# Weight-split schedule of the second block's mixing windows and output projection, with the starting group of the output projection widened

A Trainium2 kernel in raw Bass, reviewed for correctness before it was run.

## The reference

~~~python
import math
import jax, jax.numpy as jnp
from jax import lax
import numpy as np
D_MODEL = 1024
BATCH = 1
SEQ = 512
DEPTH = 1
N_Q_HEADS = 8
N_KV_HEADS = 2
HEAD_DIM = 64
Q_GROUP = N_Q_HEADS // N_KV_HEADS
ATTN_WIDTH = N_Q_HEADS * HEAD_DIM
KV_WIDTH = N_KV_HEADS * HEAD_DIM
WINDOW = 128
BLOCK = 128
N_BUCKETS = 32
MAX_DISTANCE = 128
NEG_INF = -1e30
SSM_WIDTH = D_MODEL // 2
SSM_GROUP = 16
SSM_GROUPS = SSM_WIDTH // SSM_GROUP
SSM_STATE = 64
DT_MIN = 1e-3
DT_MAX = 1e-1
N_BRANCHES = 2
D_FF = 4 * D_MODEL
IN_WIDTH = ATTN_WIDTH + 2 * KV_WIDTH + SSM_WIDTH + N_BRANCHES * D_MODEL
SPLITS = (ATTN_WIDTH, ATTN_WIDTH + KV_WIDTH, ATTN_WIDTH + 2 * KV_WIDTH,
          ATTN_WIDTH + 2 * KV_WIDTH + SSM_WIDTH, ATTN_WIDTH + 2 * KV_WIDTH + SSM_WIDTH + D_MODEL)
RMS_EPS = 1e-6
def rmsnorm(x, g):
    xf = x.astype(jnp.float32)
    y = xf * lax.rsqrt(jnp.mean(xf * xf, axis=-1, keepdims=True) + RMS_EPS)
    return (y * g.astype(jnp.float32)).astype(x.dtype)
def t5_causal_bucket(dist):
    max_exact = N_BUCKETS // 2
    d = jnp.maximum(dist, 0)
    df = jnp.maximum(d, 1).astype(jnp.float32)
    large = max_exact + (jnp.log(df / max_exact) / math.log(MAX_DISTANCE / max_exact)
                         * (N_BUCKETS - max_exact)).astype(jnp.int32)
    large = jnp.minimum(large, N_BUCKETS - 1)
    return jnp.where(d < max_exact, d, large)
def sliding_window_attention(q, k, v, sinks, rel_bias):
    B, L = q.shape[0], q.shape[1]
    nb = L // BLOCK
    qb = q.reshape(B, nb, BLOCK, N_KV_HEADS, Q_GROUP, HEAD_DIM)
    def band(t):
        tb = t.reshape(B, nb, BLOCK, N_KV_HEADS, HEAD_DIM)
        prev = jnp.pad(tb, ((0, 0), (1, 0), (0, 0), (0, 0), (0, 0)))[:, :-1]
        return jnp.concatenate([prev, tb], axis=2)
    kb, vb = band(k), band(v)
    logits = jnp.einsum('bnqkgd,bnskd->bnkgqs', qb, kb,
                        preferred_element_type=jnp.float32) * (HEAD_DIM ** -0.5)
    qi = jnp.arange(BLOCK)[:, None]
    kj = jnp.arange(2 * BLOCK)[None, :]
    dist = qi + BLOCK - kj
    band_ok = (dist >= 0) & (dist < WINDOW)
    key_pos = jnp.arange(nb)[:, None] * BLOCK - BLOCK + jnp.arange(2 * BLOCK)[None, :]
    mask = band_ok[None] & (key_pos >= 0)[:, None, :]
    bias = rel_bias.astype(jnp.float32)[t5_causal_bucket(dist)]
    bias = jnp.transpose(bias, (2, 0, 1)).reshape(N_KV_HEADS, Q_GROUP, BLOCK, 2 * BLOCK)
    logits = jnp.where(mask[None, :, None, None], logits + bias[None, None], NEG_INF)
    s = sinks.astype(jnp.float32).reshape(1, 1, N_KV_HEADS, Q_GROUP, 1, 1)
    m = jnp.maximum(jnp.max(logits, axis=-1, keepdims=True), s)
    p = jnp.exp(logits - m)
    denom = jnp.sum(p, axis=-1, keepdims=True) + jnp.exp(s - m)
    probs = (p / denom).astype(v.dtype)
    out = jnp.einsum('bnkgqs,bnskd->bnqkgd', probs, vb)
    return out.reshape(B, L, ATTN_WIDTH)
def s5_ssm(u, lam_re, lam_im, log_dt, b_re, b_im, c_re, c_im, d_skip):
    B, L = u.shape[0], u.shape[1]
    uf = u.astype(jnp.float32).reshape(B, L, SSM_GROUPS, SSM_GROUP)
    dt = jnp.exp(log_dt.astype(jnp.float32))[:, None]
    lr = lam_re.astype(jnp.float32)
    li = lam_im.astype(jnp.float32)
    mag = jnp.exp(lr * dt)
    ab_re = mag * jnp.cos(li * dt)
    ab_im = mag * jnp.sin(li * dt)
    nr = ab_re - 1.0
    den = lr * lr + li * li
    f_re = (nr * lr + ab_im * li) / den
    f_im = (ab_im * lr - nr * li) / den
    br = b_re.astype(jnp.float32)
    bi = b_im.astype(jnp.float32)
    bb_re = f_re[..., None] * br - f_im[..., None] * bi
    bb_im = f_re[..., None] * bi + f_im[..., None] * br
    bu_re = jnp.einsum('blgc,gpc->blgp', uf, bb_re)
    bu_im = jnp.einsum('blgc,gpc->blgp', uf, bb_im)
    a_re = jnp.broadcast_to(ab_re, bu_re.shape)
    a_im = jnp.broadcast_to(ab_im, bu_im.shape)
    def combine(e1, e2):
        a1r, a1i, b1r, b1i = e1
        a2r, a2i, b2r, b2i = e2
        return (a2r * a1r - a2i * a1i,
                a2r * a1i + a2i * a1r,
                a2r * b1r - a2i * b1i + b2r,
                a2r * b1i + a2i * b1r + b2i)
    _, _, h_re, h_im = lax.associative_scan(combine, (a_re, a_im, bu_re, bu_im), axis=1)
    y = (jnp.einsum('blgp,gcp->blgc', h_re, c_re.astype(jnp.float32))
         - jnp.einsum('blgp,gcp->blgc', h_im, c_im.astype(jnp.float32)))
    y = y + d_skip.astype(jnp.float32).reshape(SSM_GROUPS, SSM_GROUP) * uf
    return y.reshape(B, L, SSM_WIDTH).astype(u.dtype)
def first_inputs(seed: int = 0) -> dict:
    key = jax.random.key(seed)
    ks = jax.random.split(key, 24)
    f32 = jnp.float32
    nrm = lambda k, shape, scale: jax.random.normal(k, shape, f32) * scale
    n_idx = jnp.arange(SSM_STATE, dtype=f32)
    return {
        "x": jax.random.normal(ks[0], (BATCH, SEQ, D_MODEL), f32),
        "norm_mix_pre": 1.0 + nrm(ks[1], (DEPTH, D_MODEL), 0.05),
        "norm_mix_post": 1.0 + nrm(ks[2], (DEPTH, D_MODEL), 0.05),
        "norm_mlp_pre": 1.0 + nrm(ks[3], (DEPTH, D_MODEL), 0.05),
        "norm_mlp_post": 1.0 + nrm(ks[4], (DEPTH, D_MODEL), 0.05),
        "w_in": nrm(ks[5], (DEPTH, D_MODEL, IN_WIDTH), D_MODEL ** -0.5),
        "rel_bias": nrm(ks[6], (N_BUCKETS, N_Q_HEADS), 0.5),
        "sinks": nrm(ks[7], (DEPTH, N_Q_HEADS), 0.5),
        "lam_re": -0.5 + nrm(ks[8], (DEPTH, SSM_GROUPS, SSM_STATE), 0.02),
        "lam_im": math.pi * n_idx + nrm(ks[9], (DEPTH, SSM_GROUPS, SSM_STATE), 0.02),
        "log_dt": jax.random.uniform(ks[10], (DEPTH, SSM_GROUPS), f32,
                                     math.log(DT_MIN), math.log(DT_MAX)),
        "b_re": nrm(ks[11], (DEPTH, SSM_GROUPS, SSM_STATE, SSM_GROUP), SSM_GROUP ** -0.5),
        "b_im": nrm(ks[12], (DEPTH, SSM_GROUPS, SSM_STATE, SSM_GROUP), SSM_GROUP ** -0.5),
        "c_re": nrm(ks[13], (DEPTH, SSM_GROUPS, SSM_GROUP, SSM_STATE), SSM_STATE ** -0.5),
        "c_im": nrm(ks[14], (DEPTH, SSM_GROUPS, SSM_GROUP, SSM_STATE), SSM_STATE ** -0.5),
        "d_skip": nrm(ks[15], (DEPTH, SSM_WIDTH), 1.0),
        "w_glu": nrm(ks[16], (DEPTH, SSM_WIDTH, SSM_WIDTH), SSM_WIDTH ** -0.5),
        "w_attn_branch": nrm(ks[17], (DEPTH, ATTN_WIDTH, D_MODEL), ATTN_WIDTH ** -0.5),
        "w_ssm_branch": nrm(ks[18], (DEPTH, SSM_WIDTH, D_MODEL), SSM_WIDTH ** -0.5),
        "w_out": nrm(ks[19], (DEPTH, D_MODEL, D_MODEL), D_MODEL ** -0.5),
        "w_ff_in": nrm(ks[20], (DEPTH, D_MODEL, D_FF), D_MODEL ** -0.5),
        "w_ff_out": nrm(ks[21], (DEPTH, D_FF, D_MODEL), D_FF ** -0.5),
    }
def first_block(x, norm_mix_pre, norm_mix_post, norm_mlp_pre, norm_mlp_post, w_in, rel_bias,
              sinks, lam_re, lam_im, log_dt, b_re, b_im, c_re, c_im, d_skip, w_glu,
              w_attn_branch, w_ssm_branch, w_out, w_ff_in, w_ff_out):
    B, L = x.shape[0], x.shape[1]
    for l in range(DEPTH):
        h = rmsnorm(x, norm_mix_pre[l])
        proj = h @ w_in[l]
        q, k, v, u, g_attn, g_ssm = jnp.split(proj, SPLITS, axis=-1)
        q = q.reshape(B, L, N_Q_HEADS, HEAD_DIM)
        k = k.reshape(B, L, N_KV_HEADS, HEAD_DIM)
        v = v.reshape(B, L, N_KV_HEADS, HEAD_DIM)
        y_attn = sliding_window_attention(q, k, v, sinks[l], rel_bias) @ w_attn_branch[l]
        z = jax.nn.gelu(s5_ssm(u, lam_re[l], lam_im[l], log_dt[l], b_re[l], b_im[l],
                               c_re[l], c_im[l], d_skip[l]))
        z = z * jax.nn.sigmoid(z @ w_glu[l])
        y_ssm = z @ w_ssm_branch[l]
        merged = jax.nn.sigmoid(g_attn) * y_attn + jax.nn.sigmoid(g_ssm) * y_ssm
        x = x + rmsnorm(merged @ w_out[l], norm_mix_post[l])
        h = rmsnorm(x, norm_mlp_pre[l])
        f = jnp.square(jax.nn.relu(h @ w_ff_in[l])) @ w_ff_out[l]
        x = x + rmsnorm(f, norm_mlp_post[l])
    return x
LRU_WIDTH = D_MODEL
LRU_HEADS = 16
LRU_BLOCK = LRU_WIDTH // LRU_HEADS
CONV_WIDTH = 4
CONV_LEFT = 2
RGLRU_C = 8.0
N_DIR = 2
N_HEADS = 16
N_KV_HEADS_2 = 4
GROUP = N_HEADS // N_KV_HEADS_2
D_FF_2 = ((8 * D_MODEL // 3 + 255) // 256) * 256
N_BRANCH = 2
Q_W = N_HEADS * HEAD_DIM
KV_W = N_KV_HEADS_2 * HEAD_DIM
IN_W = 2 * LRU_WIDTH + Q_W + 2 * KV_W + N_BRANCH * D_MODEL
EPS = 1e-6
NEG_INF_2 = -1e30
def rmsnorm_2(x, g):
    xf = x.astype(jnp.float32)
    y = xf * lax.rsqrt(jnp.mean(xf * xf, axis=-1, keepdims=True) + EPS)
    return (y * g.astype(jnp.float32)).astype(x.dtype)
def centred_depthwise_conv(u, w, b):
    s = u.shape[1]
    up = jnp.pad(u, ((0, 0), (CONV_LEFT, CONV_WIDTH - 1 - CONV_LEFT), (0, 0)))
    out = up[:, 0:s] * w[0]
    for k in range(1, CONV_WIDTH):
        out = out + up[:, k:k + s] * w[k]
    return out + b
def _linear_combine(left, right):
    a1, b1 = left
    a2, b2 = right
    return a1 * a2, a2 * b1 + b2
def rg_lru(u, lam, wa, ba, wx, bx, reverse):
    bsz, s, c = u.shape
    ub = u.reshape(bsz, s, LRU_HEADS, LRU_BLOCK)
    r = jax.nn.sigmoid(jnp.einsum("bshi,hij->bshj", ub, wa.astype(jnp.float32)).reshape(bsz, s, c) + ba.astype(jnp.float32))
    i = jax.nn.sigmoid(jnp.einsum("bshi,hij->bshj", ub, wx.astype(jnp.float32)).reshape(bsz, s, c) + bx.astype(jnp.float32))
    log_a = -RGLRU_C * r * jax.nn.softplus(-lam.astype(jnp.float32))
    a = jnp.exp(log_a)
    beta = jnp.sqrt(jnp.maximum(-jnp.expm1(2.0 * log_a), 0.0))
    _, h = lax.associative_scan(_linear_combine, (a, beta * (i * u)), axis=1, reverse=reverse)
    return h
def banded_alibi_sink_attention(q, k, v, sink):
    bsz, s = q.shape[0], q.shape[1]
    nb = s // BLOCK
    qb = (q.astype(jnp.float32) * (HEAD_DIM ** -0.5)).reshape(bsz, nb, BLOCK, N_KV_HEADS_2, GROUP, HEAD_DIM)
    def key_blocks(t):
        tp = jnp.pad(t.astype(jnp.float32), ((0, 0), (BLOCK, BLOCK), (0, 0), (0, 0)))
        tp = tp.reshape(bsz, nb + 2, BLOCK, N_KV_HEADS_2, HEAD_DIM)
        return jnp.concatenate([tp[:, j:j + nb] for j in range(3)], axis=2)
    kb = key_blocks(k)
    vb = key_blocks(v)
    scores = jnp.einsum("bnqkgd,bnskd->bnkgqs", qb, kb)
    q_loc = jnp.arange(BLOCK)
    k_loc = jnp.arange(3 * BLOCK)
    dist = q_loc[:, None] + BLOCK - k_loc[None, :]
    kpos = jnp.arange(nb)[:, None] * BLOCK - BLOCK + k_loc[None, :]
    valid = (jnp.abs(dist) <= WINDOW)[None] & ((kpos >= 0) & (kpos < s))[:, None, :]
    slopes = jnp.exp2(-8.0 * (jnp.arange(N_HEADS, dtype=jnp.float32) + 1.0) / N_HEADS)
    alibi = -slopes.reshape(N_KV_HEADS_2, GROUP, 1, 1) * jnp.abs(dist).astype(jnp.float32)
    scores = jnp.where(valid[None, :, None, None], scores + alibi, NEG_INF_2)
    sink_l = sink.astype(jnp.float32).reshape(1, 1, N_KV_HEADS_2, GROUP, 1, 1)
    m = jnp.maximum(jnp.max(scores, axis=-1, keepdims=True), sink_l)
    p = jnp.exp(scores - m)
    denom = jnp.sum(p, axis=-1, keepdims=True) + jnp.exp(sink_l - m)
    o = jnp.einsum("bnkgqs,bnskd->bnqkgd", p / denom, vb)
    return o.reshape(bsz, s, Q_W)
def second_inputs(seed: int = 0) -> dict:
    key = jax.random.key(seed)
    ks = jax.random.split(key, 20)
    f32 = jnp.float32
    x = jax.random.normal(ks[0], (BATCH, SEQ, D_MODEL), f32)
    norm_mix_g = 1.0 + 0.05 * jax.random.normal(ks[1], (DEPTH, D_MODEL), f32)
    w_in = jax.random.normal(ks[2], (DEPTH, D_MODEL, IN_W), f32) * D_MODEL ** -0.5
    b_gate = 0.01 * jax.random.normal(ks[3], (DEPTH, N_BRANCH * D_MODEL), f32)
    conv_w = jax.random.normal(ks[4], (DEPTH, CONV_WIDTH, LRU_WIDTH), f32) * CONV_WIDTH ** -0.5
    conv_b = 0.01 * jax.random.normal(ks[5], (DEPTH, LRU_WIDTH), f32)
    u = jax.random.uniform(ks[6], (DEPTH, N_DIR, LRU_WIDTH), f32, minval=0.9, maxval=0.999)
    p = u ** (1.0 / RGLRU_C)
    lru_lambda = jnp.log(p) - jnp.log1p(-p)
    lru_wa = jax.random.normal(ks[7], (DEPTH, N_DIR, LRU_HEADS, LRU_BLOCK, LRU_BLOCK), f32) * LRU_BLOCK ** -0.5
    lru_ba = 0.01 * jax.random.normal(ks[8], (DEPTH, N_DIR, LRU_WIDTH), f32)
    lru_wx = jax.random.normal(ks[9], (DEPTH, N_DIR, LRU_HEADS, LRU_BLOCK, LRU_BLOCK), f32) * LRU_BLOCK ** -0.5
    lru_bx = 0.01 * jax.random.normal(ks[10], (DEPTH, N_DIR, LRU_WIDTH), f32)
    attn_sink = 0.5 * jax.random.normal(ks[11], (DEPTH, N_HEADS), f32)
    w_out = jax.random.normal(ks[12], (DEPTH, D_MODEL, D_MODEL), f32) * D_MODEL ** -0.5
    norm_ffn_g = 1.0 + 0.05 * jax.random.normal(ks[13], (DEPTH, D_MODEL), f32)
    w_ffn_in = jax.random.normal(ks[14], (DEPTH, D_MODEL, 2 * D_FF_2), f32) * D_MODEL ** -0.5
    w_ffn_out = jax.random.normal(ks[15], (DEPTH, D_FF_2, D_MODEL), f32) * D_FF_2 ** -0.5
    norm_final_g = 1.0 + 0.05 * jax.random.normal(ks[16], (D_MODEL,), f32)
    return {"x": x, "norm_mix_g": norm_mix_g, "w_in": w_in, "b_gate": b_gate,
            "conv_w": conv_w, "conv_b": conv_b, "lru_lambda": lru_lambda,
            "lru_wa": lru_wa, "lru_ba": lru_ba, "lru_wx": lru_wx, "lru_bx": lru_bx,
            "attn_sink": attn_sink, "w_out": w_out, "norm_ffn_g": norm_ffn_g,
            "w_ffn_in": w_ffn_in, "w_ffn_out": w_ffn_out, "norm_final_g": norm_final_g}
def second_block(x, norm_mix_g, w_in, b_gate, conv_w, conv_b, lru_lambda, lru_wa, lru_ba,
              lru_wx, lru_bx, attn_sink, w_out, norm_ffn_g, w_ffn_in, w_ffn_out, norm_final_g):
    bsz, s, _ = x.shape
    splits = [LRU_WIDTH, 2 * LRU_WIDTH, 2 * LRU_WIDTH + Q_W, 2 * LRU_WIDTH + Q_W + KV_W,
              2 * LRU_WIDTH + Q_W + 2 * KV_W]
    for l in range(DEPTH):
        xn = rmsnorm_2(x, norm_mix_g[l])
        proj = xn @ w_in[l]
        u, g_lru, q, k, v, z = jnp.split(proj, splits, axis=-1)
        uc = centred_depthwise_conv(u, conv_w[l], conv_b[l]).astype(jnp.float32)
        h_fwd = rg_lru(uc, lru_lambda[l, 0], lru_wa[l, 0], lru_ba[l, 0], lru_wx[l, 0], lru_bx[l, 0], False)
        h_bwd = rg_lru(uc, lru_lambda[l, 1], lru_wa[l, 1], lru_ba[l, 1], lru_wx[l, 1], lru_bx[l, 1], True)
        y_a = ((h_fwd + h_bwd) * jax.nn.gelu(g_lru.astype(jnp.float32))).astype(x.dtype)
        y_b = banded_alibi_sink_attention(
            q.reshape(bsz, s, N_HEADS, HEAD_DIM),
            k.reshape(bsz, s, N_KV_HEADS_2, HEAD_DIM),
            v.reshape(bsz, s, N_KV_HEADS_2, HEAD_DIM),
            attn_sink[l]).astype(x.dtype)
        gates = jax.nn.sigmoid(z + b_gate[l]).reshape(bsz, s, N_BRANCH, D_MODEL)
        merged = gates[:, :, 0] * y_a + gates[:, :, 1] * y_b
        x = x + merged @ w_out[l]
        xn2 = rmsnorm_2(x, norm_ffn_g[l])
        gu = xn2 @ w_ffn_in[l]
        ff_gate, ff_up = jnp.split(gu, [D_FF_2], axis=-1)
        x = x + (jax.nn.silu(ff_gate) * ff_up) @ w_ffn_out[l]
    return rmsnorm_2(x, norm_final_g)
def setup_inputs(seed=0):
    out = dict(first_inputs(seed))
    for name, value in second_inputs(seed + 1).items():
        if name != "x":
            out[name + "_2"] = value
    return out
def reference(
    x, norm_mix_pre, norm_mix_post, norm_mlp_pre, norm_mlp_post, w_in, rel_bias, sinks, lam_re,
    lam_im, log_dt, b_re, b_im, c_re, c_im, d_skip, w_glu, w_attn_branch, w_ssm_branch, w_out,
    w_ff_in, w_ff_out, norm_mix_g_2, w_in_2, b_gate_2, conv_w_2, conv_b_2, lru_lambda_2,
    lru_wa_2, lru_ba_2, lru_wx_2, lru_bx_2, attn_sink_2, w_out_2, norm_ffn_g_2, w_ffn_in_2,
    w_ffn_out_2, norm_final_g_2,
):
    x = first_block(
        x, norm_mix_pre, norm_mix_post, norm_mlp_pre, norm_mlp_post, w_in, rel_bias, sinks,
        lam_re, lam_im, log_dt, b_re, b_im, c_re, c_im, d_skip, w_glu, w_attn_branch,
        w_ssm_branch, w_out, w_ff_in, w_ff_out,
    )
    return second_block(
        x, norm_mix_g_2, w_in_2, b_gate_2, conv_w_2, conv_b_2, lru_lambda_2, lru_wa_2, lru_ba_2,
        lru_wx_2, lru_bx_2, attn_sink_2, w_out_2, norm_ffn_g_2, w_ffn_in_2, w_ffn_out_2,
        norm_final_g_2,
    )
_drawn_inputs = setup_inputs
def setup_inputs(seed=0):
    import zlib
    import numpy as np
    out = dict(_drawn_inputs(seed))
    spreads = {}
    factors = {'sinks': 8.0,
     'lam_re': 8.0,
     'b_gate_2': 8.0,
     'conv_b_2': 3.65,
     'lru_ba_2': 8.0,
     'lru_bx_2': 8.0,
     'attn_sink_2': 8.0,
     'norm_ffn_g_2': 2.791}
    for name, (base, spread) in spreads.items():
        noise = np.random.default_rng([zlib.crc32(name.encode()), seed]).standard_normal(out[name].shape)
        drawn = base * np.exp(spread * noise) if base else spread * noise
        out[name] = __import__('jax').numpy.asarray(drawn.astype(out[name].dtype))
    for name, factor in factors.items():
        out[name] = (out[name] * factor).astype(out[name].dtype)
    return out
~~~

## The kernel before

This version passed the check below.

Parts that the change does not touch are left out, as marked.

~~~python
import itertools
from contextlib import ExitStack
import numpy as np
import concourse.bass as bass
from concourse import mybir
F32 = mybir.dt.float32
F32R = mybir.dt.float32r
ALU = mybir.AluOpType
ACT = mybir.ActivationFunctionType
AX = mybir.AxisListType
P = 128
D = 1024
T = 512
DC = D // P
HD = 64
EPS = 1e-6
NBUCKET, MAXDIST = 32, 128
SSM_CH = 512
CT = SSM_CH // P
PAIRS = 16
STEP = 4
NB = T // STEP
# ... lines 23 to 27 left out
TILES = 8
RAW = 2
RAW_LATE = 4
RING = 4
AHEAD = 2
# ... lines 33 to 38 left out
MIX = []
# ... lines 40 to 42 left out
WINDOWS = [[("za", 0), ("zb", 1), ("za", 1)]]
WINDOWS += [[(kind, t) for t in (2 * j, 2 * j + 1) for kind in ("zb", "za")] for j in range(1, DC // 2)]
STAGE = [("zb", 0)]
# ... lines 46 to 52 left out
NSLAB = _n
COUNT = dict(_counts)
ORDER = list(range(NSLAB))
# ... lines 56 to 69 left out
MIX_SLAB = {key: SLAB["mix"] + i for i, key in enumerate(STAGE)}
MIX_GATES = [key for key in STAGE if key[0] != "lru"]
AFTER_ROOTS = [key for gates in WINDOWS for key in gates[2:]]
MIX_OUT = {key: OUT["mix"] + i for i, key in enumerate(MIX_GATES)}
# ... lines 74 to 81 left out
NCOL = _n
COL["b_half"] = COL["g_mix_pre"]
SW = PAIRS + CT * P
MAGIC = 1.5 * 2.0 ** 23
TWO_PI = 2.0 * np.pi
# ... lines 87 to 89 left out
TURN = 6.283185
def build(nc, slabs, params, s5p, s5bt, s5b, s5c, bias1, nd2, x_in, out):
    ctx = ExitStack()
    with ctx:
        def sb(name, shape, dt=F32):
            return ctx.enter_context(nc.sbuf_tensor(name, shape, dt))
        def sem(name):
            return ctx.enter_context(nc.semaphore(name))
# ... lines 98 to 105 left out
        R = sb("R", [P, T])
        AR = 25600
# ... lines 108 to 123 left out
        X = region(0, DC, T)
# ... lines 125 to 137 left out
        U = region(17152, CT, T)
        KV = region(19200, 2, T)
# ... lines 140 to 146 left out
        Q = region(22272, 4, T)
# ... lines 148 to 159 left out
        Y = region(8192, DC, T)
        Fo = region(4096, DC, T)
        UC = region(4096, DC, T)
# ... lines 163 to 173 left out
        OUTB = region(4096, DC, T)
# ... lines 175 to 183 left out
        def raw(n):
            return raw_fixed[:, RAW_BUF[n], :] if RAW_BUF[n] < RAW else raw_late
        gp = ctx.enter_context(nc.psum_tensor("gp", [P, 2, T], F32))
        mp = ctx.enter_context(nc.psum_tensor("mp", [P, 6, T], F32))
        s_par, s_lam = sem("params_loaded"), sem("lambda_and_dt_loaded")
        s_bc = sem("b_and_c_loaded")
        s_x = [sem(f"x_quarter{c}_loaded") for c in range(4)]
        s_raw = [sem(f"slab_loaded{i}") for i in range(RAW + 1)]
        s_bias = sem("bias_loaded")
        s_x2 = sem("x_loaded_again")
        s_nd = sem("distances_loaded")
        w_hi_ready = sem("w_hi_ready")
        w_lo_ready = sem("w_lo_ready")
        half_done = sem("half_slab_done")
        out_read = sem("output_read")
        vec_step = sem("vec_step")
        act_step = sem("act_step")
        pool_step = sem("pool_step")
        a_hi_ready, a_lo_ready = sem("a_hi_ready"), sem("a_lo_ready")
        h_val, h_hi_ready, h_lo_ready = sem("h_value"), sem("h_hi_ready"), sem("h_lo_ready")
        x_new = sem("x_updated")
        m_val = sem("merged_value")
        sq_done, sq_added = sem("square_done"), sem("square_added")
        sq_folded = sem("squares_folded")
        pair_squared, pair_added, pair_summed = sem("odd_square"), sem("pair_of_squares_added"), sem("pair_of_squares_summed")
        rms_inverted, rms_spread = sem("inverse_rms_by_token"), sem("inverse_rms_spread")
        scaled = sem("update_scaled")
        rms_sum, rms_root = sem("rms_sum"), sem("rms_root")
        disc_act, disc_vec = sem("discretise_act"), sem("discretise_vec")
        win_state, win_turned, win_ready = sem("input_weights_by_state"), sem("input_weights_turned"), sem("win_ready")
        decays_ready = sem("decay_table_ready")
        c_signed, turns_ready, tab_ready = sem("c_signed"), sem("turns_ready"), sem("rotation_table_ready")
        ca_ready = sem("c_powers_ready")
        kloc_done, kloc_kept, kloc_ready = sem("kloc_product"), sem("kloc_kept"), sem("kloc_ready")
        v_done, v_read = sem("state_inputs"), sem("state_inputs_read")
        st_ready, y_done = sem("states_ready"), sem("ssm_output")
        z_val, h_norm = sem("z_value"), sem("normalised_value")
        gate_val = sem("gate_value")
        vt_done, vt_ready = sem("v_transposed"), sem("v_ready")
        sc_done, lane_read = sem("scores_done"), sem("scores_read")
        nb_ready, ex_done = sem("maximum_ready"), sem("exponentials_done")
        inv_ready, pt_done, pt_ready = sem("inverse_sums"), sem("probs_transposed"), sem("probs_t_ready")
        at_done, at_copied = sem("attention_done"), sem("attention_copied")
        glu_sig = sem("glu_sigmoid")
        at_read = sem("attention_read")
        lg_done, lru_sig, lru_tanh, lru_act, lru_root, lru_free = (
            sem("lru_products"), sem("lru_sigmoids"), sem("lru_tanh"), sem("lru_decay"), sem("lru_root"), sem("lru_states"))
        gate_used = sem("gate_applied")
        spc_val, spc_exp, decay_ready = sem("lambda_magnitude"), sem("lambda_exp"), sem("decay_ready")
        s_out = sem("stored")
        block = ctx.enter_context(nc.Block())
        PAIRED = DC // 2
        NORM = {"n1": 0, "post1": 1, "n2": 2, "post2": 3, "n3": 4, "n4": 5, "n5": 6}
        ADDS = DC - 2
        BY_VEC = {"post1": 0, "post2": 1, "n4": 2, "n5": 3}
        FOLDED = {"n2": 0, "n3": 1}
        FOLDS = 3
        A_AT = {"n1": 0, "merged": 8, "n2": 16, "n3": 24, "uc": 32, "m2": 40, "ff2": 48}
        H_AT = {"z": 0, "y1": 3, "last_z": 11, "z2": 12, "ff": 16, "xn": 48, "n4": 56}
        NORMALISED_AT = DC
        V_AT = {"ff": 0, "uc": 32, "m2": 40, "ff2": 48}
        X_AT = {"post1": 0, "post2": 8, "ff2": 16}
        START_OUT2 = 3
        PART1 = 2 * FF1_PART + DC - FF1_PART
        PART2 = 2 * FF2_CHUNKS[0] + DC
        START = 4
        TOGETHER = 6
        START_BANKS = 6
        PLACE, FREED, _last = {}, {}, {}
        for _name, _c in _outs:
            for _k in range(_c):
                _o = OUT[_name] + _k
                if _name in ("ff", "q2", "out2") and 2 <= _k < START_BANKS:
                    PLACE[_o] = mp, _k - 2
                elif _name in ("gate_s", "u2", "g2"):
                    PLACE[_o] = gp, 0
                elif _name in ("u", "k", "v", "q", "gate_a"):
                    PLACE[_o] = gp, (_o + 1) % 2
                elif _name == "mix":
                    PLACE[_o] = gp, (_k + 1) % 2
                else:
                    PLACE[_o] = gp, _o % 2
                _key = (PLACE[_o][0] is gp, PLACE[_o][1])
                FREED[_o] = _last.get(_key, -1) + 1
                _last[_key] = _o
        def bank(name, k):
            tensor, i = PLACE[OUT[name] + k]
            return tensor[:, i, :]
        def freed_by(name, k):
            return FREED[OUT[name] + k]
        SSM_IN, SSM_OUT, SSM_LOCAL, SSM_TABLE = [7, 11, 13, 15], [12, 14, 16], 9, [6, 7, 8, 9]
        SSM_DECAY = [6, 9, 12, 14]
        Y_BANK = [5, 5, 5, 0]
        class Attention:
            def __init__(self, first, chunk0, pairs, back, forth, q, kt, k0, v0, vt, logit, pt, sinks, name):
                self.units = [(b, pp, hp) for b in range(T // P) for pp in range(pairs) for hp in range(2)]
                self.u0, self.q, self.kt, self.k0, self.v0, self.vt = first, q, kt, k0, v0, vt
                self.logit, self.pt, self.sinks, self.name, self.pairs = logit, pt, sinks, name, pairs
                self.units_of_logit = 1.0 if name else 8.0
                self.chunks, self.done = [], []
                g = chunk0
                for b, _, _ in self.units:
                    js = [(j, b - back + j) for j in range(back + forth + 1) if 0 <= b - back + j < T // P]
                    self.chunks.append([(g + n, j, kb) for n, (j, kb) in enumerate(js)])
                    g += len(js)
                    self.done.append(g)
            def span(self, u):
                return self.chunks[u][0][1] * P, (self.chunks[u][-1][1] + 1) * P
            def keys(self, u):
                return self.chunks[u][0][2] * P, (self.chunks[u][-1][2] + 1) * P
            def lanes(self, u):
                hp = self.units[u][2]
                return [(i, i % 2, 2 * hp + i // 2, 2 * (i % 2) + i // 2) for i in range(4)]
            def scores(self, i):
                return mp[:, i, :] if i < 3 else gp[:, 1, :]
            def of_heads(self, view, u):
                b, pp, hp = self.units[u]
                return view[:, 4 * pp + 2 * hp:4 * pp + 2 * hp + 2, b * P:b * P + P]
        att1 = Attention(0, 0, 1, 1, 0, Q, KV, 0, 1, VT1, logit1, PT1, "sinks", "y1")
        att2 = Attention(len(att1.units), att1.done[-1], 2, 1, 1, Q2, KV2, 0, 2, VT2, logit2, PT2, "sinks2", "")
        def by_heads(v):
            return v.rearrange("p (h q) -> p h q", h=2)
        class Tally:
            def __init__(self, eng, s):
                self.eng, self.s, self.n, self.i, self.per = eng, s, 0, 0, 0
# ... lines 309 to 352 left out
        def _(act):
            S = Tally(act, act_step)
# ... lines 355 to 473 left out
            def attention(A, slab0, gate):
# ... lines 475 to 478 left out
                def exponentials(u):
# ... lines 480 to 483 left out
                    for h in range(4):
                        L = A.logit[u % 2][:, h, lo:hi]
# ... lines 486 to 499 left out
                for u in range(n):
                    if u:
                        take_outputs(u - 1)
                    for g, j, _ in A.chunks[u]:
                        act.wait_ge(pt_done, g + 1)
                        nc.scalar.activation(A.pt[:, j, :], mp[:, 3 + g % 2, :], ACT.Copy).then_inc(pt_ready, 1)
                    if A.name and u:
                        outputs_hi(u - 1)
                    if u + 1 < n:
                        split(slab0 + u + 1 + AHEAD)
                    if u == 0 and not A.name:
                        gate(1)
                    if u + 2 < n:
                        exponentials(u + 2)
                    if u + 1 < n and (u or A.name):
                        gate(u + 1)
                take_outputs(n - 1)
# ... lines 517 to 550 left out
            split(SLAB["ff"] + START + 1)
            def ff1_part(p, last=False):
                n0 = SLAB["ff"] + PART1 * p
                for k in range(FF1_PART):
# ... lines 555 to 559 left out
                    nc.scalar.activation(h_hi[:, k, :], fbuf[k % 2], ACT.Copy).then_inc(h_hi_ready, 1)
                if last:
                    root_table()
                for m in range(DC):
                    split(n0 + AHEAD + FF1_PART + m)
                    if last and m == DC - 1:
                        split(SLAB["q2"] + AHEAD)
                    if last:
                        act.wait_ge(out_read, OUT["ff"] + PART1 * p + FF1_PART + m + 1)
                        square("post2", m, Fo[:, m, :])
            for p in range(FF1_PARTS):
                ff1_part(p, last=p == FF1_PARTS - 1)
                if p == 1:
                    act.wait_ge(spc_val, 1)
# ... lines 574 to 593 left out
            act.wait_ge(decay_ready, 1)
            ahead = itertools.count(SLAB["mix"] + AHEAD)
            def mix_gate(kind, t):
                g, row = MIX_GATES.index((kind, t)), "ba".index(kind[1])
# ... lines 598 to 603 left out
                                     scale=1.0 if sigmoid else 0.5).then_inc(out_read, 1)
            def merged_hi(t):
                act.wait_ge(h_val, V_AT["m2"] + t + 1)
                nc.scalar.activation(a_hi[:, t, :], Q2[:, t, :], ACT.Copy, scale=0.5).then_inc(a_hi_ready, 1)
            def sigmoids(j, i):
                t, tile = 2 * j + i, lru[i]
                if t >= 2:
                    act.wait_ge(lru_free, t - 1)
                for q, (kind, name, d) in enumerate((("decay", "ba", 0), ("input", "bx", 0), ("decay", "ba", 1), ("input", "bx", 1))):
                    o = 4 * t + q
                    if o % 8 < 7:
                        act.wait_ge(lg_done, 7 * j + o % 8 + 1)
                    else:
                        act.wait_ge(half_done, 2 * (MIX_SLAB["lru", j] + 1))
                    nc.scalar.activation(tile[kind][:, d, :], mp[:, o % 6, :], ACT.Sigmoid,
                                         bias=col(name, 8 * d + t)).then_inc(lru_sig, 1)
            def tanhs(j):
                act.wait_ge(lru_sig, 8 * j + 8)
                for i in range(2):
                    for d in range(2):
                        ins = nc.scalar.activation(lru[i]["beta"][:, d, :], lru[i]["decay"][:, d, :], ACT.Tanh,
                                                   scale=decay_tanh[:, 8 * d + 2 * j + i:8 * d + 2 * j + i + 1])
                    ins.then_inc(lru_tanh, 1)
            def decays_exp(j):
                for i in range(2):
                    for d in range(2):
                        ins = nc.scalar.activation(lru[i]["decay"][:, d, :], lru[i]["decay"][:, d, :], ACT.Exp,
                                                   scale=decay_exp[:, 8 * d + 2 * j + i:8 * d + 2 * j + i + 1])
                    ins.then_inc(lru_act, 1)
            def roots(j):
                for i in range(2):
                    act.wait_ge(lru_tanh, 2 * j + i + 1)
                    nc.scalar.activation(lru[i]["beta"], lru[i]["beta"], ACT.Sqrt).then_inc(lru_root, 1)
            split(next(ahead))
            split(next(ahead))
            mix_gate(*STAGE[0])
            for j, gates in enumerate(WINDOWS):
                sigmoids(j, 0)
                split(next(ahead))
                sigmoids(j, 1)
                split(next(ahead))
                if j:
                    mix_gate(*gates[0])
                tanhs(j)
                mix_gate(*gates[1 if j else 0])
                last = j == DC // 2 - 1
                if last:
                    merged_hi(2 * j - 2)
                    merged_hi(2 * j - 1)
                decays_exp(j)
                split(next(ahead))
                if not j:
                    mix_gate(*gates[1])
                roots(j)
                split(next(ahead))
                mix_gate(*gates[2])
                if j:
                    if not last:
                        merged_hi(2 * j - 2)
                        merged_hi(2 * j - 1)
                    split(next(ahead))
                    mix_gate(*gates[3])
            merged_hi(DC - 2)
            merged_hi(DC - 1)
            root_table()
            for k in range(DC):
                if k < DC - 1:
                    split(SLAB["out2"] + START_OUT2 + k)
                act.wait_ge(out_read, OUT["out2"] + k + 1)
                xc = X[:, k, :]
                nc.scalar.activation(h_hi[:, k, :], xc, ACT.Copy, scale=col("g_ffn2", k)).then_inc(h_hi_ready, 1)
                square("n4", k, xc)
            split(SLAB["ff2"] + AHEAD)
            root("n4")
            def ff2_part(part, chunks, slab0):
                o0 = OUT["ff2"] + slab0 - SLAB["ff2"]
                for c in range(chunks):
                    if slab0 + c > SLAB["ff2"]:
                        split(slab0 + AHEAD + 2 * c)
                    act.wait_ge(out_read, o0 + 2 * c + 1)
                    nc.scalar.activation(tmp[0], tmp[0], ACT.Silu).then_inc(gate_val, 1)
                    split(slab0 + AHEAD + 2 * c + 1)
                    act.wait_ge(h_val, V_AT["ff2"] + 8 * part + c + 1)
                    nc.scalar.activation(a_hi[:, c, :], fbuf[c % 2], ACT.Copy).then_inc(a_hi_ready, 1)
                if part == len(FF2_CHUNKS) - 1:
                    root_table()
                for m in range(DC):
                    split(slab0 + AHEAD + 2 * chunks + m)
                    if part == len(FF2_CHUNKS) - 1:
                        act.wait_ge(out_read, o0 + 2 * chunks + m + 1)
                        square("n5", m, X[:, m, :])
            for part, chunks in enumerate(FF2_CHUNKS):
                ff2_part(part, chunks, SLAB["ff2"] + part * PART2)
            root("n5")
        @block.vector
        def _(dve):
            V = Tally(dve, vec_step)
            TT, TS, STT = dve.tensor_tensor, dve.tensor_scalar, dve.scalar_tensor_tensor
            def split(n):
                if n >= NSLAB:
                    return
                dve.wait_ge(w_hi_ready, n + 1)
                TT(w_lo[:, n % RING, :], raw(n), w_hi[:, n % RING, :].bitcast(F32),
                   ALU.subtract).then_inc(w_lo_ready, 1)
            def take(name, k, half=None):
                dve.wait_ge(half_done, 2 * (SLAB[name] + k + 1) if half is None else 2 * SLAB[name] + half)
                return bank(name, k)
            def add_square(kind, c):
                if c == 0 or c == DC - 1:
                    return
                dve.wait_ge(sq_done, 8 * NORM[kind] - PAIRED + c + 1)
                if c >= 2:
                    dve.wait_ge(sq_added, ADDS * BY_VEC[kind] + c - 1)
                TT(ssum, ssum, sq[c % 2], ALU.add).then_inc(sq_added, 1)
            def fold_squares(kind):
                for k in range(FOLDS):
                    dve.wait_ge(sq_done, 8 * NORM[kind] - PAIRED + 2 * k + 4)
                    if k:
                        dve.wait_ge(sq_folded, FOLDS * FOLDED[kind] + k)
                    TT(Fo[:, 0:2, :], Fo[:, 0:2, :], Fo[:, 2 * k + 2:2 * k + 4, :], ALU.add).then_inc(sq_folded, 1)
            def invert_root(kind, keep=True):
                dve.wait_ge(rms_root, NORM[kind] + 1)
                dve.reciprocal(by_token, by_token).then_inc(rms_inverted, 1)
                dve.wait_ge(rms_spread, NORM[kind] + 1)
                if keep:
# ... lines 729 to 895 left out
            def attention(A, between):
# ... lines 897 to 938 left out
                for u in range(n):
# ... lines 940 to 943 left out
                    if u + 2 < n:
                        logits(u + 2)
                    if A.name and u:
                        outputs_low(u - 1)
                    if u + 1 < n:
# ... lines 949 to 1021 left out
            split(SLAB["ff"] + START + 1)
            def ff1_part(p, last=False):
                s0 = PART1 * p
                def relu_squared(k):
# ... lines 1026 to 1040 left out
                for m in range(DC):
                    split(SLAB["ff"] + AHEAD + s0 + FF1_PART + m)
                    if last and m == DC - 1:
                        split(SLAB["q2"] + AHEAD)
                    if last and m:
                        add_square("post2", m - 1)
                    src = take("ff", s0 + FF1_PART + m)
# ... lines 1048 to 1067 left out
            for p in range(FF1_PARTS):
# ... lines 1069 to 1072 left out
                if p == 2:
                    decay_constants()
                ff1_part(p, last=p == FF1_PARTS - 1)
            invert_root("post2", keep=False)
            dve.wait_ge(out_read, OUT["ff"] + PART1 * FF1_PARTS)
# ... lines 1078 to 1093 left out
                evacuate("q2", m, Q2[:, m, :])
                normalised2(m - START)
            for m in range(2):
                evacuate("k2", m, KV2[:, m, :])
                normalised2(4 + m)
            for m in range(2):
                evacuate("v2", m, KV2[:, 2 + m, :])
                normalised2(6 + m)
            h_low(H_AT["xn"] + DC - 1, DC - 1, tmp[(DC - 1) % 2])
            def inputs2(u):
                m = u // 2
                split(SLAB["u2"] + AHEAD + u)
                if u % 2:
                    a_low("uc", m, UC[:, m, :])
                    return
                x, y = tmp[m % 2], UC[:, m, :]
                dve.wait_ge(out_read, OUT["u2"] + u + 1)
                V.run(TS(y, x, col("conv_w", 16 + m), col("conv_b", m), ALU.mult, ALU.add))
                V.run(STT(out=y[:, 2:T], in0=x[:, 0:T - 2], scalar=col("conv_w", m), in1=y[:, 2:T],
                          op0=ALU.mult, op1=ALU.add))
                V.run(STT(out=y[:, 1:T], in0=x[:, 0:T - 1], scalar=col("conv_w", 8 + m), in1=y[:, 1:T],
                          op0=ALU.mult, op1=ALU.add))
                STT(out=y[:, 0:T - 1], in0=x[:, 1:T], scalar=col("conv_w", 24 + m), in1=y[:, 0:T - 1],
                    op0=ALU.mult, op1=ALU.add).then_inc(h_val, 1)
            dve.wait_ge(decay_ready, 1)
            dve.wait_ge(s_nd, 16)
            attention(att2, inputs2)
            dve.wait_ge(at_read, att2.u0 + len(att2.units))
            ahead = itertools.count(SLAB["mix"] + AHEAD)
            def apply_gate(kind, t):
                y = (Q2 if kind == "zb" else G2)[:, t, :]
                dve.wait_ge(out_read, MIX_OUT[kind, t] + 1)
                sigmoid = (kind, t) in AFTER_ROOTS
                STT(out=y, in0=tmp["ba".index(kind[1])], scalar=2.0 if sigmoid else 1.0, in1=y,
                    op0=ALU.mult if sigmoid else ALU.add, op1=ALU.mult).then_inc(gate_used, 1)
            def gated_inputs(j, i):
                t, x = 2 * j + i, lru[i]["input"]
                dve.wait_ge(lru_sig, 4 * t + 4)
                V.up(TT(x, x, UC[:, t, :].unsqueeze(1).to_broadcast([P, 2, T]), ALU.mult))
            def states(j, i):
                t, tile = 2 * j + i, lru[i]
                a, x, beta = tile["decay"], tile["input"], tile["beta"]
                dve.wait_ge(lru_act, t + 1)
                dve.wait_ge(lru_root, t + 1)
                V.run(STT(out=beta, in0=a, scalar=1.0, in1=beta, op0=ALU.add, op1=ALU.mult))
                V.run(TT(x, x, beta, ALU.mult))
                V.up(dve.tensor_tensor_scan(UC[:, t, :], a[:, 0, :], x[:, 0, :], 0.0, ALU.mult, ALU.add))
                V.run(dve.tensor_tensor_scan(beta[:, 1, ::-1], a[:, 1, ::-1], x[:, 1, ::-1], 0.0, ALU.mult, ALU.add))
                TT(UC[:, t, :], UC[:, t, :], beta[:, 1, :], ALU.add).then_inc(lru_free, 1)
            def merged(t):
                dve.wait_ge(lru_free, t + 1)
                dve.wait_ge(gate_used, max(MIX_GATES.index((kind, t)) for kind in ("za", "zb")) + 1)
                V.run(TT(UC[:, t, :], UC[:, t, :], G2[:, t, :], ALU.mult))
                TT(Q2[:, t, :], Q2[:, t, :], UC[:, t, :], ALU.add).then_inc(h_val, 1)
            def merged_low(t):
                a_low("m2", t, Q2[:, t, :], 0.5)
            split(next(ahead))
            split(next(ahead))
            apply_gate(*STAGE[0])
            for j, gates in enumerate(WINDOWS):
                gated_inputs(j, 0)
                split(next(ahead))
                gated_inputs(j, 1)
                split(next(ahead))
                if j:
                    merged(2 * j - 1)
                    apply_gate(*gates[0])
                apply_gate(*gates[1 if j else 0])
                last = j == DC // 2 - 1
                if last:
                    merged_low(2 * j - 2)
                    merged_low(2 * j - 1)
                split(next(ahead))
                if not j:
                    apply_gate(*gates[1])
                states(j, 0)
                split(next(ahead))
                apply_gate(*gates[2])
                if last:
                    split(next(ahead))
                    merged(2 * j)
                states(j, 1)
                if not last:
                    merged(2 * j)
                if j and not last:
                    merged_low(2 * j - 2)
                    merged_low(2 * j - 1)
                    split(next(ahead))
                if j:
                    apply_gate(*gates[3])
            merged_low(DC - 2)
            merged(DC - 1)
            merged_low(DC - 1)
            for k in range(DC):
                if k < DC - 1:
                    split(SLAB["out2"] + START_OUT2 + k)
                xc = X[:, k, :]
                TT(xc, xc, take("out2", k), ALU.add).then_inc(out_read, 1)
                h_low(H_AT["n4"] + k, k, xc, col("g_ffn2", k))
                add_square("n4", k)
            split(SLAB["ff2"] + AHEAD)
            invert_root("n4")
            def ff2_part(part, chunks, slab0):
                s0 = slab0 - SLAB["ff2"]
                for c in range(chunks):
                    for e in range(2):
                        if s0 + 2 * c + e:
                            split(slab0 + AHEAD + 2 * c + e)
                        TT(tmp[e], take("ff2", s0 + 2 * c + e), R[:, :], ALU.mult).then_inc(out_read, 1)
                    dve.wait_ge(out_read, OUT["ff2"] + s0 + 2 * c + 2)
                    dve.wait_ge(gate_val, 8 * part + c + 1)
                    TT(fbuf[c % 2], tmp[0], tmp[1], ALU.mult).then_inc(h_val, 1)
                    for q in ([c - 1] if c else []) + ([c] if c == chunks - 1 else []):
                        a_low("ff2", q, fbuf[q % 2], skip=8 * part)
                for m in range(DC):
                    split(slab0 + AHEAD + 2 * chunks + m)
                    src = take("ff2", s0 + 2 * chunks + m)
                    TT(X[:, m, :], X[:, m, :], src, ALU.add).then_inc(out_read, 1)
                    if part == len(FF2_CHUNKS) - 1:
                        add_square("n5", m)
            for part, chunks in enumerate(FF2_CHUNKS):
                ff2_part(part, chunks, SLAB["ff2"] + part * PART2)
            invert_root("n5", keep=False)
            for c in range(DC):
                STT(out=OUTB[:, c, :], in0=X[:, c, :], scalar=col("g_fin2", c), in1=mp[:, 5, :], op0=ALU.mult,
                    op1=ALU.mult).then_inc(x_new, 1)
        @block.tensor
        def _(pe):
            def gemm(name, k, tiles, outs, x_hi, x_lo, ready=None, first=None, then={}):
                n = SLAB[name] + k
                pe.wait_ge(w_lo_ready, n + 1)
                for e in range(outs):
                    m = (outs * k if first is None else first) + e
                    dst = bank(name, m)
                    if freed_by(name, m) > 0:
                        pe.wait_ge(out_read, freed_by(name, m))
                    for t in range(tiles):
                        if ready:
                            ready(t)
                        cols = slice((e * tiles + t) * P, (e * tiles + t + 1) * P)
                        hi, lo = w_hi[:, n % RING, cols], w_lo[:, n % RING, cols]
                        pe.matmul(dst, hi, x_hi(t), start=t == 0, stop=False)
                        pe.matmul(dst, hi, x_lo(t), start=False, stop=False)
                        ins = pe.matmul(dst, lo, x_hi(t), start=False, stop=t == tiles - 1)
                        if t in then:
                            then[t]()
                    ins.then_inc(half_done, 2 // outs)
            def a(t):
                return a_hi[:, t, :]
            def al(t):
# ... lines 1244 to 1262 left out
            def mean_of_folded(kind):
                pe.wait_ge(sq_folded, FOLDS * (FOLDED[kind] + 1))
                for c in range(2):
                    for b in range(T // P):
                        ins = pe.matmul(mp[:, 5, b:b + 1], Fo[:, c, b * P:(b + 1) * P], ones[:, 0:1],
                                        start=c == 0 and b == 0, stop=c == 1, skip_group_check=True)
                ins.then_inc(rms_sum, 1)
            def keep_clock(name, count):
# ... lines 1271 to 1302 left out
            def sum_x_squares():
                for p in range(PAIRED):
                    pe.wait_ge(pair_added, p + 1)
                    for b in range(T // P):
                        ins = pe.matmul(mp[:, 5, b:b + 1], pair_sum[p % 2][:, b * P:(b + 1) * P], ones[:, 0:1],
                                        start=p == 0 and b == 0, stop=p == PAIRED - 1, skip_group_check=True)
                    ins.then_inc(rms_sum if p == PAIRED - 1 else pair_summed, 1)
            def turn_win(k):
# ... lines 1311 to 1340 left out
            def outputs(ct):
# ... lines 1342 to 1354 left out
                for s in range(STEP):
                    for part in range(2):
                        for pr in range(4):
                            rows, q = slice(32 * pr, 32 * pr + 32), 4 * ct + pr
                            ins = pe.matmul(mp[rows, bank, s * NB + 1:(s + 1) * NB], ca[:, part, s + 1, q, :],
                                            st_b[:, part, pr, 0:NB - 1], start=False,
                                            stop=s == STEP - 1 and part == 1, skip_group_check=True)
                ins.then_inc(y_done, 1)
            def transpose_values(A):
# ... lines 1364 to 1367 left out
            def attention(A, between):
# ... lines 1369 to 1394 left out
                for u in range(n):
                    b, pp, _ = A.units[u]
                    pe.wait_ge(ex_done, A.u0 + u + 1)
                    for x, (g, j, kb) in enumerate(A.chunks[u]):
                        if x == 2 and u + 2 < n:
                            scores(u + 2)
                        if g >= 2:
# ... lines 1402 to 1405 left out
                        ins.then_inc(pt_done, 1)
                    if u + 2 < n and len(A.chunks[u]) < 3:
                        scores(u + 2)
                    between(u + 1)
# ... lines 1410 to 1452 left out
            keep_clock("ff", 12)
            def ff1_part(p, last=False):
                s0, h0 = PART1 * p, H_AT["ff"] + FF1_PART * p
                for k in range(0 if p else START, FF1_PART):
                    a_stage("ff", s0 + k, then={} if p or k > START else {1: lambda: spread("n2")})
                for m in range(DC):
                    gemm("ff", s0 + FF1_PART + m, FF1_PART, 1, h, hl,
                         (lambda t: pe.wait_ge(h_lo_ready, h0 + t + 1)) if m == 0 else None,
                         then={5: lambda: first_squares("post2")} if last and m == DC - 1 else {})
            start_stage("ff", "n2", START, TOGETHER, {START - 2: lambda: mean_of_folded("n2")})
            for p in range(FF1_PARTS):
                ff1_part(p, last=p == FF1_PARTS - 1)
            keep_clock("q2", 5)
            last_square("post2")
# ... lines 1467 to 1512 left out
            pe.wait_ge(lru_sig, 4 * DC)
            start_stage("out2", "m2", START_OUT2, at_hand=DC - 2)
            for k in range(START_OUT2, DC):
                a_stage("out2", k)
            def ff2_part(part, chunks, s0):
# ... lines 1518 to 1521 left out
                for m in range(DC):
                    gemm("ff2", s0 + 2 * chunks + m, chunks, 1, a, al,
                         (lambda t: pe.wait_ge(a_lo_ready, A_AT["ff2"] + 8 * part + t + 1)) if m == 0 else None,
                         then={chunks - 2: lambda: first_squares("n5")}
                         if part == len(FF2_CHUNKS) - 1 and m == DC - 1 else {})
            for part, chunks in enumerate(FF2_CHUNKS):
                ff2_part(part, chunks, part * PART2)
            last_square("n5")
            spread("n5")
def tiles_of(w, order_in=None, order_out=None):
    if order_in is not None:
        w = w.reshape(-1, HD, w.shape[1])[np.array(order_in)].reshape(w.shape)
    if order_out is not None:
        w = w.reshape(w.shape[0], -1, HD)[:, np.array(order_out)].reshape(w.shape)
    k, n = w.shape[0] // P, w.shape[1] // P
    return w.reshape(k, P, n, P).transpose(2, 0, 1, 3)
def lay_out(v):
    f = {k: np.asarray(a)[0] if a.ndim > 1 and a.shape[0] == 1 else np.asarray(a) for k, a in v.items()}
    stream = []
    def put(tiles):
# ... lines 1542 to 1585 left out
    def column(a, order=None):
        a = a.reshape(-1, HD)
        if order is not None:
            n = len(order)
            a = np.concatenate([a[i:i + n][np.array(order)] for i in range(0, a.shape[0], n)])
# ... lines 1591 to 1606 left out
    G, N = f["lam_re"].shape
    C = SSM_CH // G
# ... lines 1609 to 1642 left out
def kernel(**inputs):
# ... lines 1644 to 1648 left out
    args = {k: nc.dram_tensor(k, a.shape, F32, kind="ExternalInput").ap() for k, a in arrays.items()}
    out = nc.dram_tensor("out_t", (P, DC, T), F32, kind="ExternalOutput").ap()
# ... lines 1651 to 1655 left out
~~~

## The change

The change starts the second block's output projection with four weight slabs together instead of three, so that the tensor engine has more work at hand while the last merged tiles are finished. To have the fourth slab ready, the vector engine splits one more slab inside the last mixing window, and the scalar engine one more just after the window loop. On the vector engine the low halves of merged tiles 0 to 3 move one window later. The window's extra split moves ahead of the second state scan, so weights are prepared earlier and the scan no longer delays them.

~~~diff
--- before.py
+++ after.py
@@ -242,9 +242,9 @@
         H_AT = {"z": 0, "y1": 3, "last_z": 11, "z2": 12, "ff": 16, "xn": 48, "n4": 56}
         NORMALISED_AT = DC
         V_AT = {"ff": 0, "uc": 32, "m2": 40, "ff2": 48}
         X_AT = {"post1": 0, "post2": 8, "ff2": 16}
-        START_OUT2 = 3
+        START_OUT2 = 4
         PART1 = 2 * FF1_PART + DC - FF1_PART
         PART2 = 2 * FF2_CHUNKS[0] + DC
         START = 4
         TOGETHER = 6
@@ -662,8 +662,9 @@
                         merged_hi(2 * j - 2)
                         merged_hi(2 * j - 1)
                     split(next(ahead))
                     mix_gate(*gates[3])
+            split(next(ahead))
             merged_hi(DC - 2)
             merged_hi(DC - 1)
             root_table()
             for k in range(DC):
@@ -1152,8 +1153,11 @@
             apply_gate(*STAGE[0])
             for j, gates in enumerate(WINDOWS):
                 gated_inputs(j, 0)
                 split(next(ahead))
+                if j >= 2:
+                    merged_low(2 * j - 4)
+                    merged_low(2 * j - 3)
                 gated_inputs(j, 1)
                 split(next(ahead))
                 if j:
                     merged(2 * j - 1)
@@ -1168,18 +1172,16 @@
                     apply_gate(*gates[1])
                 states(j, 0)
                 split(next(ahead))
                 apply_gate(*gates[2])
+                if j:
+                    split(next(ahead))
                 if last:
                     split(next(ahead))
                     merged(2 * j)
                 states(j, 1)
                 if not last:
                     merged(2 * j)
-                if j and not last:
-                    merged_low(2 * j - 2)
-                    merged_low(2 * j - 1)
-                    split(next(ahead))
                 if j:
                     apply_gate(*gates[3])
             merged_low(DC - 2)
             merged(DC - 1)
~~~

## The check

The check is the build for the chip, then a run in the instruction-level simulator with its race detector on. The run must end, and the outputs must be finite and agree with the reference within bounds. The ways it can end:

A. it passes
B. a data race: two accesses to the same memory (SBUF, PSUM or DRAM) that nothing orders, a PSUM bank conflict among them
C. a semaphore race: a wait that different increments can meet, or an increment or clear that is not ordered with a wait and can change what the wait sees
D. deadlock or hang: instructions wait on each other for ever, whether the build finds the cycle, the simulator stops, or the run times out
E. NaN or inf turns up in an output or on the way
F. wrong values: finite, but they differ from the reference by more than the check allows
G. a read of memory that was never written or still holds another tile's data, or an access out of bounds
H. the build refuses the kernel: no space, an operand or instruction that the hardware rules do not allow, or a check of the builder such as low-precision accumulation
I. the chip stops the program with an error

## The review, before the run

**Split counts in the windows.** Both engines must split every slab once, in stream order, because `w_hi_ready` and `w_lo_ready` are plain counts (`dve.wait_ge(w_hi_ready, n + 1)`).
- Scalar engine before: 2 + 4 + 5 + 5 + 5 = 21 splits, mix+2 to mix+22. The loop then continued at out2+3, so out2 = mix+20. The new `split(next(ahead))` makes 22, ending at out2+3.
- Vector engine after: 2 + 4 + 5 + 5 + 6 = 22, also ending at out2+3.

The two agree, and they match `START_OUT2 = 4`.

**Deadlock in the windows.** The scalar split of out2+3 reuses the ring slot of mix+19. It stands after `mix_gate(*gates[3])`, which consumes that slab's output. The vector engine's matching split waits for it. By then the vector engine has applied gates[1] and gates[2] and split mix+19, so no cycle appears. In windows 1 and 2 the moved split waits for a scalar split that follows `merged_hi(2j-2)` and `merged_hi(2j-1)`. Their inputs come from `merged`, earlier on the vector engine. Safe.

**merged_low.** The order is now 0,1 (j=2), 2,3 then 4,5 (j=3), then 6,7. Each runs after its `merged_hi` and after the lru products that read that chunk. Complete and in order.

**PSUM.** The four starting outputs use two gp banks and mp banks 0 and 1. `pe.wait_ge(lru_sig, 4 * DC)` frees the mp banks. Safe.

**The loop after the windows deserves the least trust.** It is unchanged on both engines: `if k < DC - 1: split(SLAB["out2"] + START_OUT2 + k)`, followed by `split(SLAB["ff2"] + AHEAD)`. Let F be `SLAB["ff2"]`, which is out2+8.
- Before: k = 0..6 gives out2+3 to out2+9 = F+1, then F+2. Contiguous.
- After: k = 0..6 gives out2+4 to out2+10 = F+2, and then F+2 again.

Slab F+2 is split twice on both engines. The vector `split` shows no guard against a repeat, and `n >= NSLAB` does not apply. The bound should have become `k < DC - 2`, or the trailing split should have gone.

**Consequences of the repeat.**
1. The first vector split of F+2 raises `w_lo_ready` to F+3. A count of this kind must be what lets the loader refill that raw buffer (the loader is not shown). The next slab for it, F+4 or F+5, is then loaded by DMA. The repeated scalar and vector splits read `raw(F+2)` again, and nothing orders those reads against that DMA write.
2. The repeated vector split waits only for `w_hi_ready >= F+3`, already met by the first scalar split. It can read `w_hi[:, (F+2) % RING, :]` while the repeated scalar split rewrites it.
3. Both counts stay one too high. The tensor engine's `pe.wait_ge(w_lo_ready, n + 1)` for F+3 is met before F+3 is split. Raw buffers are refilled one slab early from there on.

Depending on timing, F+2 could hold another slab's weights and the result could be wrong. Unordered accesses to the raw buffer and the `w_hi` slot come earlier, and the race detector is on.

**Other outcomes.** `w_hi_ready` and `w_lo_ready` each have one producing engine, so extra counts there do not make a wait ambiguous. Early refills could put two loads on one `s_raw` semaphore. The Trainium skill's DMA page warns that two transfers in flight on one semaphore make an intermediate count meaningless, so a semaphore report is possible, but it comes after the repeated reads. Surplus counts do not block anyone, so a hang is unlikely. No shapes, dtypes or numerics change.

Chances: A 3%, B 79%, C 7%, D 3%, E 1%, F 5%, G 1%, H 1%, I 0%.

Forecast: B.

## The result

The version failed with a data race.

~~~text
RaceCondition: Single-core race (core 0)
READ(arena) without proper synchronization with prior op WRITE(arena) that updates slab_loaded2 to 160, but this READ only waited on slab_loaded2 >= 144. The prior op is SDMA packets on HWDGE queue of SP (qSPDynamicHW) engines 0,1,2,3,4,5,6,7,8,9,10,11,12,13,14,15 (#179 on engine 0).
Prior Instruction I-399 :  SP DMACopy wait:S[w_lo_ready]>=167 out=[dt.float32@arena_set+18688:[[25600, 128], [1, 1024]]] in=[dt.float32@slabs_set+22151168:[[1024, 128], [1, 1024]]] queue=qSPDynamicHW mode=Copy oob_is_err=True cce_op=AluOpType.bypass single_packet=False ant_dge_precooked=True  update:S[slab_loaded2]+=16
Current Instruction I-2043 : ACT Activation wait:S[half_slab_done]>=326 out=[dt.float32r@w_hi_set+2048:[[4096, 128], [1, 1024]]] in=[dt.float32@arena_set+18688:[[25600, 128], [1, 1024]], 0, 1, 0] func=ActivationFunctionType.Copy  update:S[w_hi_ready]++1
~~~

## The repair

A later version passed the same check. Against the failing version:

~~~diff
--- before.py
+++ after.py
@@ -662,19 +662,19 @@
                         merged_hi(2 * j - 2)
                         merged_hi(2 * j - 1)
                     split(next(ahead))
                     mix_gate(*gates[3])
             split(next(ahead))
             merged_hi(DC - 2)
             merged_hi(DC - 1)
             root_table()
             for k in range(DC):
-                if k < DC - 1:
+                if k < DC + AHEAD - START_OUT2:
                     split(SLAB["out2"] + START_OUT2 + k)
                 act.wait_ge(out_read, OUT["out2"] + k + 1)
                 xc = X[:, k, :]
                 nc.scalar.activation(h_hi[:, k, :], xc, ACT.Copy, scale=col("g_ffn2", k)).then_inc(h_hi_ready, 1)
                 square("n4", k, xc)
             split(SLAB["ff2"] + AHEAD)
             root("n4")
             def ff2_part(part, chunks, slab0):
                 o0 = OUT["ff2"] + slab0 - SLAB["ff2"]
@@ -1181,19 +1181,19 @@
                 states(j, 1)
                 if not last:
                     merged(2 * j)
                 if j:
                     apply_gate(*gates[3])
             merged_low(DC - 2)
             merged(DC - 1)
             merged_low(DC - 1)
             for k in range(DC):
-                if k < DC - 1:
+                if k < DC + AHEAD - START_OUT2:
                     split(SLAB["out2"] + START_OUT2 + k)
                 xc = X[:, k, :]
                 TT(xc, xc, take("out2", k), ALU.add).then_inc(out_read, 1)
                 h_low(H_AT["n4"] + k, k, xc, col("g_ffn2", k))
                 add_square("n4", k)
             split(SLAB["ff2"] + AHEAD)
             invert_root("n4")
             def ff2_part(part, chunks, slab0):
                 s0 = slab0 - SLAB["ff2"]
~~~

## Which parts matter

Each of these was run through the same check:

- only the part of the repair at lines 671 to 671 (from `if k < DC - 1:`) of the failing version: deadlocked ("DeadlockException: Deadlock detected! / simulate(): machine quiescent with 12 timeline(s) still parked — deadlock: /   core 0 I-10604: parked on SemWait { wait: SyncWait { sync_type: semaphore, id: 116, ant_name: Some("output_read"), wait_mode: sem_ge_imm, wait_value: Some(169), wait_reg: None }, receive_overhead_ns: 12 }")
- only the part of the repair at lines 1190 to 1190 (from `if k < DC - 1:`) of the failing version: failed with a data race ("RaceCondition: Single-core race (core 0) / READ(w_hi) without proper synchronization with prior op WRITE(w_hi) which is Activation instruction #723, but this READ is only synchronized with Activation instructions through #721. / Prior Instruction I-2043 : ACT Activation wait:S[half_slab_done]>=326 out=[dt.float32r@w_hi_set+2048:[[4096, 128], [1, 1024]]] in=[dt.float32@arena_set+18688:[[25600, 128], [1, 1024]], 0, 1, 0] func=ActivationFunctionType.Copy  update:S[w_hi_ready]++1")

## Why

**The fault.** `START_OUT2` went from 3 to 4, and one split was added on each engine: in the last mixing window on the vector engine, just after the window loop on the scalar engine. The loops after the windows kept their bound: `if k < DC - 1: split(SLAB["out2"] + START_OUT2 + k)`, followed by `split(SLAB["ff2"] + AHEAD)`. That bound was right only for `START_OUT2 = 3`.

The message fixes the slab numbers.
- The loader's DMA waits for `w_lo_ready >= 167`, which is the count once slabs 0 to 166 have each been split.
- The activation waits for `half_slab_done >= 326`, or 2 × 163. With `RING = 4` this is the wait to reuse the slot of slab 162 for slab 166.
- Its output offset, 2048, is ring slot 2, and 166 % 4 = 2.
- The DMA's source offset, 22151168, is 169 × 131072, so it loads slab 169.

Hence `SLAB["ff2"] + AHEAD` is 166, `ff2` starts at 164 and `out2` at 156. The loop's k = 6 gives 156 + 4 + 6 = 166, and the trailing call gives 166 again. With 3, k = 6 gave 165.

**Order of events.** The vector engine's first split of 166, at k = 6, raises `w_lo_ready` to 167. That releases the DMA that puts slab 169 into the same raw buffer and moves `slab_loaded2` to 160. The scalar engine's trailing split of 166 then reads that buffer. It waits only for `slab_loaded2 >= 144`, the load that brought slab 166. Nothing orders this read against the new load, and the detector stops there.

**The repair.** Both changed lines use `k < DC + AHEAD - START_OUT2`, which is k < 6. The loop now ends at slab 165 and the trailing call makes the only split of 166. With `START_OUT2 = 3` the formula gives 7, the old bound. This cures the fault: no wait is added, and the second read and second increment are gone. The new splits, the moved `merged_low` calls and `START_OUT2 = 4` all stay in the passing version.

Both lines are needed, as the runs of parts show.
- **Line 671 alone (scalar).** On the vector engine, the k = 6 split of 166 comes before that trip's `TT(xc, xc, take("out2", k), ALU.add).then_inc(out_read, 1)`. It waits for `w_hi_ready >= 167`. On the scalar engine, `act.wait_ge(out_read, OUT["out2"] + k + 1)` at k = 6 comes before its only split of 166, which stands after the loop. The vector engine waits for that later scalar split, while the scalar engine waits for the vector addition that follows the blocked split. The run deadlocked.
- **Line 1190 alone (vector).** The scalar engine still splits 166 twice. The vector engine's single split, after the loop, finds `w_hi_ready >= 167` already met by the first scalar split. It reads `w_hi` while the repeat, I-2043, may be writing it. The tool reports that pair: the writer is activation #723, and the reader is synchronised through #721. If `square` issues one activation, #721 is the `h_hi` copy of k = 7, #722 the square and #723 the repeated split.

**Not settled.** The scalar wait at k = 6 would be for `output_read` 169, the value in the deadlock report, if `OUT["out2"]` is 162. The engine of I-10604 is not named, and the table behind `OUT` is left out. Dropping the trailing split on both engines would also remove the repeat (not run). Which values the failing version would have produced is not shown.

## On a chip

Yes, it could do harm: the DMA that loads slab 169 and the repeated read of slab 166 have no order between them, and the surplus `w_lo_ready` count would let the tensor engine start a later slab before its low half is written, so wrong weights are possible, depending on timing. This rests on the code, on the tool's message, and on the Trainium skill's "Trainium Architecture — The Big Picture", which calls unsynchronised concurrent access to the same memory a real hazard; no chip run is shown.

## The review in hindsight

The review was right in cause and letter. The deciding step was to follow the slab sequence past the edited lines into a loop the diff does not touch: "After: k = 0..6 gives out2+4 to out2+10 = F+2, and then F+2 again." Counting the window splits first had shown that both engines now reach out2+3 before that loop, as `START_OUT2 = 4` requires.

Its first consequence is the reported race: the extra read of `raw(F+2)` against a refill for "F+4 or F+5". The DMA's source offset settles it as F+5, slab 169. Its second consequence, a vector read of `w_hi` against the repeated scalar write, is the kind of race that the run with only the vector line repaired reported.

## What to carry to other kernels

When a stream of numbered work items is consumed by several loops and one loop's start moves, write out the item numbers across every boundary and check that each appears exactly once; the stale bound may lie in a loop the change leaves alone. A repeated item in a counted semaphore protocol can be a race, because the first pass may already have released the buffer for refill. Fix such a bound on every engine that walks the stream: here a repair on one engine alone gave a deadlock or another race.
